# A change to a kernel

A Trainium2 kernel in Tile. Each change is traced through the code before it is run; then its result is given, and at the end why.

## The inputs

From the reference program:

~~~python
D_MODEL = 2048
BATCH = 1
SEQ = 512
DEPTH = 1
SWA_Q_HEADS = 32
SWA_KV_HEADS = 4
SWA_HEAD_DIM = 64
SWA_WINDOW = 128
SWA_BLOCK = 128
ROPE_THETA = 500000.0
ROPE_DIM = SWA_HEAD_DIM // 4
DN_K_HEADS = 16
DN_V_HEADS = 32
DN_HEAD_K = 128
DN_HEAD_V = 128
DN_CONV = 4
DN_CHUNK = 64
EPS = 1e-6
SWA_Q = SWA_Q_HEADS * SWA_HEAD_DIM
SWA_KV = SWA_KV_HEADS * SWA_HEAD_DIM
DN_KEY = DN_K_HEADS * DN_HEAD_K
DN_VAL = DN_V_HEADS * DN_HEAD_V
DN_CONV_CH = 2 * DN_KEY + DN_VAL
IN_SIZES = (SWA_Q, SWA_KV, SWA_KV, SWA_Q, DN_CONV_CH, DN_VAL, DN_V_HEADS, DN_V_HEADS, D_MODEL, D_MODEL)
IN_WIDTH = sum(IN_SIZES)
kernel_name = "hybrid_swa_sink_gated_deltanet_adaln"
_drawn_inputs = setup_inputs
def setup_inputs(seed: int = 0) -> dict:
    key = jax.random.key(seed)
    ks = jax.random.split(key, 20)
    D = D_MODEL
    nrm = jax.random.normal
    x = nrm(ks[0], (BATCH, SEQ, D), jnp.float32)
    c = nrm(ks[1], (BATCH, D), jnp.float32)
    offs = jax.random.randint(ks[2], (BATCH, 1), 0, 4096, dtype=jnp.int32)
    positions = (jnp.arange(SEQ, dtype=jnp.int32)[None, :] + offs).astype(jnp.int32)
    w_ada = nrm(ks[3], (DEPTH, D, 3 * D), jnp.float32) * (0.5 * D ** -0.5)
    b_ada = nrm(ks[4], (DEPTH, 3 * D), jnp.float32) * 0.01
    norm_w = 1.0 + 0.02 * nrm(ks[5], (DEPTH, D), jnp.float32)
    w_in = nrm(ks[6], (DEPTH, D, IN_WIDTH), jnp.float32) * (D ** -0.5)
    q_norm_w = 1.0 + 0.02 * nrm(ks[7], (DEPTH, SWA_HEAD_DIM), jnp.float32)
    k_norm_w = 1.0 + 0.02 * nrm(ks[8], (DEPTH, SWA_HEAD_DIM), jnp.float32)
    sinks = nrm(ks[9], (DEPTH, SWA_Q_HEADS), jnp.float32)
    conv_w = nrm(ks[10], (DEPTH, DN_CONV, DN_CONV_CH), jnp.float32) * 0.5
    a_log = jnp.log(jax.random.uniform(ks[11], (DEPTH, DN_V_HEADS), jnp.float32, 1.0, 16.0))
    dt = jnp.exp(jax.random.uniform(ks[12], (DEPTH, DN_V_HEADS), jnp.float32,
                                    float(np.log(1e-3)), float(np.log(1e-1))))
    dt_bias = dt + jnp.log(-jnp.expm1(-dt))
    dn_norm_w = 1.0 + 0.02 * nrm(ks[13], (DEPTH, DN_HEAD_V), jnp.float32)
    w_o_swa = nrm(ks[14], (DEPTH, SWA_Q, D), jnp.float32) * (SWA_Q ** -0.5)
    w_o_dn = nrm(ks[15], (DEPTH, DN_VAL, D), jnp.float32) * (DN_VAL ** -0.5)
    w_out = nrm(ks[16], (DEPTH, D, D), jnp.float32) * (D ** -0.5)
    return {"x": x, "c": c, "positions": positions, "w_ada": w_ada, "b_ada": b_ada,
            "norm_w": norm_w, "w_in": w_in, "q_norm_w": q_norm_w, "k_norm_w": k_norm_w,
            "sinks": sinks, "conv_w": conv_w, "a_log": a_log, "dt_bias": dt_bias,
            "dn_norm_w": dn_norm_w, "w_o_swa": w_o_swa, "w_o_dn": w_o_dn, "w_out": w_out}
def setup_inputs(seed=0):
    import zlib
    import numpy as np
    out = dict(_drawn_inputs(seed))
    spreads = {}
    factors = {'b_ada': 8.0,
     'norm_w': 8.0,
     'q_norm_w': 8.0,
     'k_norm_w': 8.0,
     'sinks': 8.0,
     'a_log': 2.78,
     'dn_norm_w': 8.0}
    for name, (base, spread) in spreads.items():
        noise = np.random.default_rng([zlib.crc32(name.encode()), seed]).standard_normal(out[name].shape)
        drawn = base * np.exp(spread * noise) if base else spread * noise
        out[name] = __import__('jax').numpy.asarray(drawn.astype(out[name].dtype))
    for name, factor in factors.items():
        out[name] = (out[name] * factor).astype(out[name].dtype)
    return out
~~~

## The kernel

This version passes the check below. Parts that the changes do not touch are left out, as marked.

~~~python
import math
from contextlib import ExitStack
import concourse.bass as bass
import concourse.tile as tile
from concourse import mybir
F32 = mybir.dt.float32
F32R = mybir.dt.float32r
I32 = mybir.dt.int32
AF = mybir.ActivationFunctionType
ALU = mybir.AluOpType
AX = mybir.AxisListType
PSUM = bass.MemoryType.PSUM
DRAM = bass.MemoryType.DRAM
P = 128
T = 512
D = 2048
KT = D // P
NTB = T // P
EPS = 1e-6
KH = 16
VH = 32
QH = 32
HD = 64
# ... lines 24 to 28 left out
NST = 3
STW = 4 * 320 + NST * 4 * P
class Layer:
# ... lines 32 to 38 left out
    def dump(self, name, ap):
        if name in self.dbg:
            self.nc.sync.dma_start(out=self.dbg[name], in_=ap)
    def split(self, hi, lo, src):
        self.nc.scalar.copy(out=hi, in_=src)
        self.nc.vector.tensor_tensor(out=lo, in0=src, in1=hi.bitcast(F32), op=ALU.subtract)
    def rsqrt(self, pool, x, n, tag):
# ... lines 46 to 50 left out
        for _ in range(3):
            nc.vector.scalar_tensor_tensor(out=t, in0=y, scalar=-0.5, in1=y, op0=ALU.mult, op1=ALU.mult)
# ... lines 53 to 74 stand in the diff
    def mm3(self, ps, w, x, first, last):
        nc = self.nc
        (wh, wl), (xh, xl) = w, x
# ... lines 78 to 93 stand in the diff
    def build(self):
        tc, nc, a = self.tc, self.nc, self.a
        with ExitStack() as es:
            self.const = es.enter_context(tc.tile_pool(name="const", bufs=1))
            self.dram = es.enter_context(tc.tile_pool(name="scratch", bufs=1, space=DRAM))
            self.dnc_es = ExitStack()
            self.dnc = self.dnc_es.enter_context(tc.tile_pool(name="dnc", bufs=1, side="right"))
            self.consts()
            self.hpool = es.enter_context(tc.tile_pool(name="h", bufs=1))
            hh = self.hh = self.hpool.tile([P, KT, T], F32R, name="hh")
            hl = self.hl = self.hpool.tile([P, KT, T], F32R, name="hl")
            with ExitStack() as st:
                self.startup(st)
            if self.stop == "startup":
# ... lines 108 to 132 stand in the diff
            self.attention()
# ... lines 134 to 136 left out
    def consts(self):
        nc, a, const = self.nc, self.a, self.const
        def load(name, shape, src, dt=F32):
# ... lines 140 to 152 left out
        self.dnwh = const.tile([P, 1], F32, name="dnwh")
        nc.vector.tensor_scalar(out=self.dnwh, in0=self.dnw, scalar1=0.5, scalar2=None, op0=ALU.mult)
        self.vtok_a = const.tile([P, NTB, 256], F32, name="vtok_a")
    def startup(self, st):
        tc, nc, a, const = self.tc, self.nc, self.a, self.const
        sp = st.enter_context(tc.tile_pool(name="st1", bufs=1))
        pa = st.enter_context(tc.tile_pool(name="st_acc", bufs=1, space=PSUM))
        pt = st.enter_context(tc.tile_pool(name="st_t", bufs=1, space=PSUM))
# ... lines 161 to 163 left out
        s2 = xs.enter_context(tc.tile_pool(name="stx", bufs=2))
        for tb in range(NTB):
            xt = s2.tile([P, D], F32, tag="xt", name="xt")
            nc.sync.dma_start(out=xt, in_=a["x"][tb * P : (tb + 1) * P, :])
            junk = s2.tile([P, D], F32, tag="junk", name="junk", bufs=1)
# ... lines 169 to 180 left out
        s2 = st.enter_context(tc.tile_pool(name="st2", bufs=2))
        ch = sp.tile([P, KT], F32, name="ch")
        nc.vector.tensor_scalar(out=ch, in0=self.cT, scalar1=0.5, scalar2=None, op0=ALU.mult)
        th = sp.tile([P, KT], F32, name="cth")
# ... lines 185 to 220 left out
            scale = sp.tile([P, 4], F32, tag="scale", name="scale", bufs=2)
# ... lines 222 to 256 left out
    def gates(self, sp, pt, bd):
        nc, a, dnc = self.nc, self.a, self.dnc
        S = [P, NTB, VH]
# ... lines 260 to 290 left out
        pg = pt.tile([P, 4, P], F32, tag="misc", name="pg")
# ... lines 292 to 297 left out
        self.kd = dnc.tile(S, F32, name="kd")
# ... lines 299 to 310 left out
        for src, dst in ((G, self.g_rows), (EG, self.eg_rows), (beta, self.b_rows)):
# ... lines 312 to 319 left out
    def conv(self, pool, ps, t, y):
        nc = self.nc
        w = self.convh[:, t, :]
        nc.scalar.activation(y, ps, AF.Copy, scale=w[:, 3:4])
# ... lines 324 to 327 left out
        th = pool.tile([P, T], F32, tag="th", name="th")
        nc.scalar.activation(th, y, AF.Tanh)
        nc.vector.scalar_tensor_tensor(out=y, in0=th, scalar=1.0, in1=y, op0=ALU.add, op1=ALU.mult)
    def deltanet(self):
        tc, nc, a = self.tc, self.nc, self.a
        dram = self.dram
        self.lt_d = dram.tile([2, 2, 16, 4, HD, HD], F32, name="lt_d")
        self.lab_d = dram.tile([VH, HD, 4, HD], F32, name="lab_d")
# ... lines 336 to 338 left out
        self.k_d = dram.tile([KH, P, T], F32, name="k_d")
        self.o_d = dram.tile([VH, P, T], F32, name="o_d")
        with ExitStack() as ps:
            self.pmm = ps.enter_context(tc.tile_pool(name="pmm", bufs=2, space=PSUM))
# ... lines 343 to 384 stand in the diff
        ss = wk.tile([P, NTB], F32, tag="ss", name="ss")
        nc.vector.tensor_scalar(out=ss, in0=pss, scalar1=EPS, scalar2=None, op0=ALU.add)
# ... lines 387 to 418 stand in the diff
        nc.gpsimd.affine_select(
# ... lines 420 to 427 stand in the diff
            s = slice(k2 * HD, (k2 + 1) * HD)
            nc.sync.dma_start(
                out=A[s].rearrange("u j i -> u (j i)"), in_=self.lt_d[b, k2].rearrange("h c j i -> (h c) (j i)")
            )
            nc.sync.dma_start(
                out=bet[s],
                in_=self.b_rows.rearrange("h (c k i) -> k (h c) i", c=4, k=2)[k2, b * HD : (b + 1) * HD, :],
            )
        nb = wk.tile([P, HD], F32, tag="nbet", name="nbet", bufs=1)
# ... lines 437 to 443 stand in the diff
            t = tmp[:, : m * n].rearrange("p (j i) -> p j i", j=m)
            eng.tensor_tensor(
                out=t,
                in0=A[:, m : m + 1, m + 1 :].to_broadcast([P, m, n]),
                in1=A[:, :m, m : m + 1].to_broadcast([P, m, n]),
# ... lines 449 to 455 stand in the diff
            eng.tensor_copy(out=t, in_=A[:HD, :, q * 16 : (q + 1) * 16].rearrange("u j i -> u i j"))
# ... lines 457 to 486 stand in the diff
        nc.sync.dma_start(out=kT, in_=self.kT_d[g])
        sq = wk.tile([P, T], F32, tag="th", name="sq")
        nc.scalar.activation(sq, q, AF.Square)
        pss = self.psm.tile([P, NTB], F32, tag="ss", name="pss")
        for c in range(NTB):
# ... lines 492 to 510 stand in the diff
            qd.append(qe)
            b, hl = h // 16, h % 16
            t = self.tt[h % 4]
            for k2 in range(2):
                s = slice(k2 * HD, (k2 + 1) * HD)
                nc.sync.dma_start(out=t[s, :, s], in_=self.ts_d[b, k2, hl].rearrange("c j i -> j c i"))
# ... lines 517 to 528 stand in the diff
                nc.tensor.matmul(pu[0:HD, e, c, :], lhsT=Y[HD:P, e, c, :], rhs=TT[e][HD:P, c, HD:P], start=True, stop=True)
        for e in range(2):
            nc.vector.tensor_tensor(
                out=TT[e][0:HD, :, HD:P],
                in0=pu[0:HD, e],
# ... lines 534 to 539 stand in the diff
        for c in range(NTB):
            if c:
                pp = self.psc.tile([P, 2, P], F32, tag="sc", name="pp")
                nc.tensor.matmul(pp, lhsT=kT[:, sl(c)], rhs=S, start=True, stop=True)
                r = wk.tile([P, 2, P], F32, tag="r", name="r", bufs=1)
                for e in range(2):
                    nc.vector.scalar_tensor_tensor(
# ... lines 547 to 562 stand in the diff
                    nc.vector.tensor_scalar(
# ... lines 564 to 569 stand in the diff
                if c == 0:
                    nc.vector.tensor_copy(out=Sn, in_=pd)
                else:
                    for e in range(2):
                        nc.vector.scalar_tensor_tensor(
                            out=Sn[:, e, :], in0=S[:, e, :], scalar=self.egl[:, c, 2 * g + e : 2 * g + e + 1],
# ... lines 576 to 594 stand in the diff
                out=ms[:, e, :], in0=osq[:, e, :], scalar=1.0 / P, in1=epsq, op0=ALU.mult, op1=ALU.add
            )
# ... lines 597 to 602 stand in the diff
            nc.vector.tensor_tensor(out=z[e], in0=pt, in1=z[e], op=ALU.mult)
# ... lines 604 to 615 stand in the diff
                for kt in range(KT):
                    raw = wk.tile([P, T], F32, tag="oraw", name="oraw")
# ... lines 618 to 636 stand in the diff
        posi = wk.tile([P, T], I32, tag="r0", name="posi", bufs=1)
        nc.sync.dma_start(out=posi, in_=a["positions"].partition_broadcast(P))
        fr = keep.tile([P, 1], F32, name="freq")
# ... lines 640 to 662 left out
    def rope(self, wk, x):
# ... lines 664 to 669 left out
# ... lines 670 to 685 stand in the diff
            nc.sync.dma_start(out=blk, in_=a["k_blk"])
            mask = keep.tile([P, 2 * P], F32, name="mask")
            nc.sync.dma_start(out=mask, in_=a["k_mask"])
            sink = keep.tile([P, QH], F32, name="sink")
            nc.sync.dma_start(out=sink, in_=a["sinks"].partition_broadcast(P))
            qw = keep.tile([P, 1], F32, name="qw")
            nc.sync.dma_start(out=qw, in_=a["qnw"])
# ... lines 693 to 705 stand in the diff
                    nc.tensor.matmul(pss, lhsT=blk, rhs=sq, start=True, stop=True)
                    ms = rwk.tile([P, T], F32, tag="kms", name="kms")
                    nc.vector.tensor_scalar(out=ms, in0=pss, scalar1=1.0 / HD, scalar2=EPS, op0=ALU.mult, op1=ALU.add)
                    rk = self.rsqrt(rwk, ms, T, "ark")
                    k = rwk.tile([P, T], F32, tag="ak", name="ak")
                    nc.vector.scalar_tensor_tensor(out=k, in0=ps, scalar=kw, in1=rk, op0=ALU.mult, op1=ALU.mult)
                    self.rope(rwk, k)
                    for e in range(2):
                        d = keep.tile([P, T], F32, name=f"kd{2 * t + e}")
# ... lines 715 to 737 stand in the diff
            for tb in range(NTB):
                nc.tensor.matmul(
                    pss[:, tb, 2 * p : 2 * p + 2], lhsT=sq[:, tb * P : (tb + 1) * P], rhs=blk[:, 0 : HD + 1 : HD],
# ... lines 741 to 743 left out
            qs.append(q)
        ss = wk.tile([P, NTB * 8], F32, tag="ss", name="ss")
        nc.vector.tensor_scalar(
# ... lines 747 to 759 stand in the diff
            isl = slice(i * P, (i + 1) * P)
            r = rs[:, i, :]
            mx = wk.tile([P, 8], F32, tag="mx", name="mx")
            sm = {}
            for pp in range(2):
                for e in range(2):
                    b = slice(e * HD, (e + 1) * HD)
                    ps = self.psS.tile([P, 2, 2 * P], F32, tag="S", name="S")
                    t = wk.tile([P, 2, 2 * P], F32, tag="sm", name="sm", bufs=5)
                    for j in range(2):
# ... lines 770 to 773 left out
                        sm[2 * (2 * pp + j) + e] = t[:, j, :]
                    nc.vector.tensor_tensor(
                        out=t[:, :, k0:], in0=ps[:, :, k0:], in1=mask[:, k0:].unsqueeze(1).to_broadcast([P, 2, nk]),
                        op=ALU.add,
# ... lines 778 to 783 stand in the diff
            es = wk.tile([P, 8], F32, tag="es", name="es")
            nc.vector.tensor_tensor(out=es, in0=sk, in1=mx, op=ALU.subtract)
            nc.scalar.activation(es, es, AF.Exp)
            nc.vector.tensor_scalar(out=mx, in0=mx, scalar1=-1.0, scalar2=None, op0=ALU.mult)
            den = wk.tile([P, 8], F32, tag="den", name="den")
            for h in range(8):
                t = sm[h][:, k0:]
                nc.scalar.activation(
                    t, t, AF.Exp, scale=r[:, h : h + 1], bias=mx[:, h : h + 1], accum_out=den[:, h : h + 1]
                )
            nc.vector.tensor_tensor(out=den, in0=den, in1=es, op=ALU.add)
            nc.vector.reciprocal(out=den, in_=den)
# ... lines 796 to 801 stand in the diff
                for kb in kbs:
# ... lines 803 to 805 left out
                    if kb:
# ... lines 807 to 834 stand in the diff
            for cg in range(4):
# ... lines 836 to 842 stand in the diff
                        kt = 4 * u + kk
                        for tb in range(NTB):
                            tsl = slice(tb * P, (tb + 1) * P)
                            self.mm3(pss[tb], (yh[:, kt, tsl], yl[:, kt, tsl]), (hi[:, s], lo[:, s]), kt == 0, kt == KT - 1)
                for tb in range(NTB):
# ... lines 848 to 850 left out
# ... lines 851 to 876 stand in the diff
# ... lines 877 to 912 left out
    half = 8
# ... lines 914 to 925 left out
    blk = (n[:, None] // HD == n[None, :] // HD).astype(np.float32)
# ... lines 927 to 950 left out
~~~

## The check

Each version is built for the chip and then run in the instruction-level simulator with its race detector on. The run must end, and the outputs must be finite and agree with the reference within bounds. A version can fail by a data race, a semaphore race, a deadlock, NaN or inf, wrong values, a read of memory that it has not written, or a refusal by the build. The simulator fills memory that was never written with NaN and refuses most reads of bytes that still belong to an earlier tile. Tile gives a tile its slot at its first write; tiles of one tag take their slots in the order in which the code first writes them, while other ready work may be reordered; a deadlock over slots is found when the kernel is built.

## Change 1, to the kernel above

~~~diff
--- before.py
+++ after.py
@@ -53,22 +53,70 @@
             nc.vector.tensor_tensor(out=t, in0=t, in1=x, op=ALU.mult)
             nc.vector.scalar_tensor_tensor(out=y, in0=t, scalar=1.5, in1=y, op0=ALU.add, op1=ALU.mult)
         return y
+    def beside(self, gen, rate=1.0, queue="dn"):
+        self.side.setdefault(queue, []).append([gen, rate, 0.0])
+    def pump(self):
+        for q in list(self.side.values()):
+            if not q:
+                continue
+            q[0][2] += q[0][1]
+            while q and q[0][2] >= 1.0:
+                q[0][2] -= 1.0
+                if next(q[0][0], True):
+                    q.pop(0)
+    def launch(self, f):
+        f()
+        yield
+    def drain(self, queue):
+        for gen, _, _ in self.side.get(queue, []):
+            for _ in gen:
+                pass
+        self.side[queue] = []
+    def plan(self):
+        a, jobs = self.a, []
+        wi = lambda name, t: jobs.append((name, a["w_ch"][t]))
+        for g in range(NST, KH):
+            wi(f"k{g}", 16 + g)
+        for j in range(KT):
+            wi(f"mb{j}", 96 + j)
+        for g in range(KH):
+            wi(f"q{g}", g)
+            for e in (2 * g, 2 * g + 1):
+                wi(f"v{e}", 32 + e)
+            for e in (2 * g, 2 * g + 1):
+                wi(f"z{e}", 64 + e)
+        ma = lambda r: [wi(f"ma{j}", 146 + j) for j in r]
+        ma(range(0, 3))
+        for half in range(2):
+            jobs += [(f"od{half}_{j}", a["w_od"][half, j]) for j in range(KT)]
+            ma(range(3 + 2 * half, 5 + 2 * half))
+        for t in range(2):
+            wi(f"ak{t}", 128 + t)
+        for n in range(4):
+            for j in range(4):
+                wi(f"aq{4 * n + j}", 112 + 4 * n + j)
+            for j in range(4):
+                wi(f"ag{4 * n + j}", 130 + 4 * n + j)
+        ma(range(7, 16))
+        jobs += [(f"os{j}", a["w_os"][j]) for j in range(KT)]
+        jobs += [(f"out{c}_{u}", a["w_out"][c, u]) for c in range(4) for u in range(4)]
+        self.jobs, self.ready, self.fetched, self.used = jobs, [], 0, 0
     def fetch(self, upto):
         nc = self.nc
         while self.fetched < min(upto, len(self.jobs)):
-            src, n = self.jobs[self.fetched]
-            raw = self.wraw.tile([P, n], F32, tag="raw", name="raw")
+            src = self.jobs[self.fetched][1]
+            raw = self.wraw.tile([P, 2048], F32, tag="raw", name="raw")
             nc.sync.dma_start(out=raw, in_=src)
             parts = []
-            for o in range(0, n, 1024):
-                w = min(1024, n - o)
-                hi = self.whl.tile([P, w], F32R, tag="whi", name="whi")
-                lo = self.whl.tile([P, w], F32R, tag="wlo", name="wlo")
-                self.split(hi, lo, raw[:, o : o + w])
+            for o in range(0, 2048, 1024):
+                hi = self.whl.tile([P, 1024], F32R, tag="whi", name="whi")
+                lo = self.whl.tile([P, 1024], F32R, tag="wlo", name="wlo")
+                self.split(hi, lo, raw[:, o : o + 1024])
                 parts.append((hi, lo))
             self.ready.append(parts)
             self.fetched += 1
-    def weights(self):
+    def weights(self, name):
+        assert self.jobs[self.used][0] == name, (self.jobs[self.used][0], name)
         self.fetch(self.used + 2)
         self.used += 1
         return self.ready.pop(0)
@@ -78,16 +126,22 @@
         nc.tensor.matmul(ps, lhsT=wh, rhs=xh, start=first, stop=False)
         nc.tensor.matmul(ps, lhsT=wh, rhs=xl, start=False, stop=False)
         nc.tensor.matmul(ps, lhsT=wl, rhs=xh, start=False, stop=last)
-    def channel_tile(self, xh, xl, n=1, k0=0):
+    def channel_tile(self, name, xh=None, xl=None):
+        xh, xl = (self.hh, self.hl) if xh is None else (xh, xl)
         ps = self.pmm.tile([P, T], F32, tag="mm", name="mm")
-        for u in range(n):
-            parts = self.weights()
-            for kt in range(16):
-                hi, lo = parts[kt // 8]
-                s = slice((kt % 8) * P, (kt % 8) * P + P)
-                k = k0 + u * 16 + kt
-                self.mm3(ps, (hi[:, s], lo[:, s]), (xh[:, k, :], xl[:, k, :]), u == 0 and kt == 0, u == n - 1 and kt == 15)
+        parts = self.weights(name)
+        for kt in range(KT):
+            hi, lo = parts[kt // 8]
+            s = slice((kt % 8) * P, (kt % 8) * P + P)
+            self.mm3(ps, (hi[:, s], lo[:, s]), (xh[:, kt, :], xl[:, kt, :]), kt == 0, kt == KT - 1)
+            if kt % 2:
+                self.pump()
         return ps
+    def merge_gate(self, name, j, dst):
+        ps = self.channel_tile(f"{name}{j}")
+        th = self.gwk.tile([P, T], F32, tag="mth", name="mth")
+        self.nc.scalar.activation(th, ps, AF.Tanh, scale=0.5)
+        self.nc.sync.dma_start(out=dst[j], in_=th)
     def transpose4(self, dst, src_cols):
         for c in range(4):
             self.nc.tensor.transpose(dst[:, c * P : (c + 1) * P], src_cols(c), self.ident)
@@ -108,25 +162,19 @@
                 return
             self.wraw = es.enter_context(tc.tile_pool(name="wraw", bufs=2))
             self.whl = es.enter_context(tc.tile_pool(name="whl", bufs=3))
-            self.jobs, self.ready, self.fetched, self.used = [], [], 0, 0
-            wi = a["w_ch"]
-            self.jobs += [(wi[16 + g], 2048) for g in range(NST, KH)]
-            for g in range(KH):
-                self.jobs += [(wi[g], 2048), (wi[32 + 2 * g], 2048), (wi[33 + 2 * g], 2048), (wi[64 + 2 * g], 2048), (wi[65 + 2 * g], 2048)]
-            self.jobs += [(a["w_od"][0, j], 2048) for j in range(KT)]
-            for j in range(KT):
-                self.jobs += [(a["w_od"][1, j], 2048), (wi[96 + j], 2048)]
-            self.jobs += [(wi[128 + j], 2048) for j in range(2)]
-            for n in range(4):
-                self.jobs += [(wi[112 + 4 * n + j], 2048) for j in range(4)]
-                self.jobs += [(wi[130 + 4 * n + j], 2048) for j in range(4)]
-            self.jobs += [(wi[146 + j], 2048) for j in range(KT)]
-            self.jobs += [(a["w_os"][j], 2048) for j in range(KT)]
-            self.jobs += [(a["w_out"][c, u], 2048) for c in range(4) for u in range(4)]
+            self.gwk = es.enter_context(tc.tile_pool(name="gwk", bufs=1))
+            self.ma_d = self.dram.tile([KT, P, T], F32, name="ma_d")
+            self.mb_d = self.dram.tile([KT, P, T], F32, name="mb_d")
+            self.ao_d = self.dram.tile([KT, P, T], F32, name="ao_d")
+            self.yb_d = self.dram.tile([KT, P, T], F32, name="yb_d")
+            self.side = {}
+            self.plan()
             self.deltanet()
             self.dnc_es.close()
             if self.stop == "deltanet":
                 return
+            gp = es.enter_context(tc.tile_pool(name="gp", bufs=1, reuse_waits="tile"))
+            self.gate_bc = gp.tile([P, D], F32, name="gate_bc")
             self.branch_b()
             if self.stop == "branch_b":
                 return
@@ -343,42 +391,51 @@
             self.ptp = ps.enter_context(tc.tile_pool(name="ptp", bufs=2, space=PSUM))
             self.psm = ps.enter_context(tc.tile_pool(name="psm", bufs=1, space=PSUM))
             self.psc = ps.enter_context(tc.tile_pool(name="psc", bufs=3, space=PSUM))
-            solve = None
+            sol = ps.enter_context(tc.tile_pool(name="sol", bufs=1, side="right"))
             with ExitStack() as sa:
                 wk = sa.enter_context(tc.tile_pool(name="dnA", bufs=2))
                 for g in range(KH):
                     if g < NST:
                         y = self.kst[g]
                     else:
-                        ps_k = self.channel_tile(self.hh, self.hl)
-                        y = wk.tile([P, T], F32, tag="y", name="y")
+                        ps_k = self.channel_tile(f"k{g}")
+                        y = wk.tile([P, T], F32, tag="y", name="y", bufs=3)
                         self.conv(wk, ps_k, 16 + g, y)
-                    self.keys(wk, g, y)
-                    if g == 8:
-                        solve = self.solve(wk, 0, nc.vector)
-                    if solve:
-                        self.step(solve, 16)
-                self.step(solve, 1000)
+                    self.beside(self.keys(wk, g, y))
+                    if g == 7:
+                        self.beside(self.launch(lambda: self.beside(self.solve(sol, 0), 0.4, "solve")))
+                for j in range(2):
+                    self.merge_gate("mb", j, self.mb_d)
+                self.drain("dn")
+            self.beside(self.solve(sol, 1), 0.4, "solve")
+            for q in self.side["solve"]:
+                q[1] = 0.6
             with ExitStack() as sb:
-                wk = sb.enter_context(tc.tile_pool(name="dnB", bufs=2))
+                wk = sb.enter_context(tc.tile_pool(name="dnB", bufs=2, reuse_waits="tile"))
                 self.tt = []
                 for n in range(4):
                     t = wk.tile([P, NTB, P], F32, tag=f"tt{n}", name=f"tt{n}", bufs=1)
                     nc.gpsimd.memset(t[HD:P, :, 0:HD], 0.0)
                     self.tt.append(t)
-                solve = self.solve(wk, 1, nc.gpsimd)
+                for j in range(2, KT):
+                    self.merge_gate("mb", j, self.mb_d)
+                for q in self.side["solve"]:
+                    q[1] = 0.25
                 for g in range(KH):
-                    self.step(solve, 10 if g < 7 else 1000)
+                    if g == 7:
+                        self.drain("solve")
                     self.heads(wk, g)
+                for j in range(3):
+                    self.merge_gate("ma", j, self.ma_d)
+                self.drain("dn")
         self.dump("o", self.o_d)
-    def step(self, gen, n):
-        for _ in range(n):
-            if next(gen, True):
-                return
     def keys(self, wk, g, y):
         nc = self.nc
         sq = wk.tile([P, T], F32, tag="sq", name="sq")
         nc.scalar.activation(sq, y, AF.Square)
+        E = [self.decay(wk, 2 * g + e) for e in range(2)]
+        yield
+        yield
         pss = self.psm.tile([P, NTB], F32, tag="ss", name="pss")
         for c in range(NTB):
             nc.tensor.matmul(pss[:, c : c + 1], lhsT=sq[:, c * P : (c + 1) * P], rhs=self.ones[:, 0:1], start=True, stop=True)
@@ -387,32 +444,36 @@
         rk = self.rsqrt(wk, ss, NTB, "rk")
         pt = self.ptp.tile([P, T], F32, tag="tp", name="ptk")
         self.transpose4(pt, lambda c: y[:, c * P : (c + 1) * P])
+        yield
         k = wk.tile([P, NTB, P], F32, tag="k", name="k")
         nc.vector.tensor_tensor(
             out=k, in0=pt.rearrange("p (c d) -> p c d", c=4), in1=rk.unsqueeze(2).to_broadcast([P, NTB, P]), op=ALU.mult
         )
         nc.sync.dma_start(out=self.k_d[g], in_=k.rearrange("p c d -> p (c d)"))
+        yield
+        yield
         pt = self.ptp.tile([P, T], F32, tag="tp", name="ptkT")
         self.transpose4(pt, lambda c: k[:, c, :])
         kT = wk.tile([P, T], F32, tag="kT", name="kT")
         nc.scalar.copy(out=kT, in_=pt)
         nc.sync.dma_start(out=self.kT_d[g], in_=kT)
+        yield
+        yield
         pk = self.ptp.tile([P, NTB, P], F32, tag="tp", name="pkk")
         for c in range(NTB):
             sl = slice(c * P, (c + 1) * P)
             nc.tensor.matmul(pk[:, c, :], lhsT=kT[:, sl], rhs=kT[:, sl], start=True, stop=True)
         for e in range(2):
             h = 2 * g + e
-            E = wk.tile([P, NTB, P], F32, tag="E", name="E", bufs=3)
-            self.decay(wk, h, E)
-            nc.vector.tensor_tensor(out=E, in0=pk, in1=E, op=ALU.mult)
+            nc.vector.tensor_tensor(out=E[e], in0=pk, in1=E[e], op=ALU.mult)
             b, hl = h // 16, h % 16
             for k2 in range(2):
                 s = slice(k2 * HD, (k2 + 1) * HD)
-                nc.sync.dma_start(out=self.lt_d[b, k2, hl].rearrange("c j i -> j c i"), in_=E[s, :, s])
-            nc.sync.dma_start(out=self.lab_d[h], in_=E[0:HD, :, HD:P])
-    def decay(self, wk, h, E):
-        nc = self.nc
+                nc.sync.dma_start(out=self.lt_d[b, k2, hl].rearrange("c j i -> j c i"), in_=E[e][s, :, s])
+            nc.sync.dma_start(out=self.lab_d[h], in_=E[e][0:HD, :, HD:P])
+    def decay(self, wk, h):
+        nc = self.nc
+        E = wk.tile([P, NTB, P], F32, tag="E", name="E", bufs=4)
         nc.sync.dma_start(out=E.rearrange("p c i -> p (c i)"), in_=self.g_rows[h].partition_broadcast(P))
         ng = self.neg_g[:, :, h].unsqueeze(2).to_broadcast([P, NTB, P])
         nc.gpsimd.tensor_tensor(out=E, in0=E, in1=ng, op=ALU.add)
@@ -420,8 +481,10 @@
             out=E, in_=E, pattern=[[0, NTB], [1, P]], compare_op=ALU.is_ge, fill=NEG, base=0, channel_multiplier=-1
         )
         nc.scalar.activation(E, E, AF.Exp)
-    def solve(self, wk, b, eng):
-        nc = self.nc
+        return E
+    def solve(self, wk, b):
+        nc = self.nc
+        eng = nc.vector
         A = wk.tile([P, HD, HD], F32, tag="A", name="A", bufs=1)
         bet = wk.tile([P, HD], F32, tag="bet", name="bet", bufs=1)
         for k2 in range(2):
@@ -437,7 +500,7 @@
         eng.tensor_scalar(out=nb, in0=bet, scalar1=-1.0, scalar2=None, op0=ALU.mult)
         eng.tensor_tensor(out=A, in0=A, in1=nb.unsqueeze(1).to_broadcast([P, HD, HD]), op=ALU.mult)
         eng.memset(A.rearrange("u j i -> u (j i)")[:, 0 : HD * HD : HD + 1], 1.0)
-        yield False
+        yield
         for m in range(1, HD - 1):
             n = HD - 1 - m
             tmp = wk.tile([P, 1024], F32, tag="atmp", name="atmp", bufs=1)
@@ -449,7 +512,7 @@
                 op=ALU.mult,
             )
             eng.tensor_tensor(out=A[:, :m, m + 1 :], in0=A[:, :m, m + 1 :], in1=t, op=ALU.add)
-            yield False
+            yield
         for q in range(4):
             tmp = wk.tile([P, 1024], F32, tag="atmp", name="atmp", bufs=1)
             t = tmp.rearrange("p (i j) -> p i j", j=HD)[:HD]
@@ -457,30 +520,48 @@
             nc.sync.dma_start(
                 out=self.ta_d[b].rearrange("h c i j -> (h c) (i j)")[:, q * 1024 : (q + 1) * 1024], in_=tmp[:HD]
             )
-            yield False
+            yield
         eng.tensor_tensor(out=A, in0=A, in1=bet.unsqueeze(2).to_broadcast([P, HD, HD]), op=ALU.mult)
         for k2 in range(2):
             s = slice(k2 * HD, (k2 + 1) * HD)
             nc.sync.dma_start(
                 out=self.ts_d[b, k2].rearrange("h c j i -> (h c) (j i)"), in_=A[s].rearrange("u j i -> u (j i)")
             )
-        yield False
+        yield
     def heads(self, wk, g):
         nc = self.nc
         sl = lambda c: slice(c * P, (c + 1) * P)
-        psq = self.channel_tile(self.hh, self.hl)
+        psq = self.channel_tile(f"q{g}")
         q = wk.tile([P, T], F32, tag="y", name="yq", bufs=3)
         self.conv(wk, psq, g, q)
-        v = []
+        ys, z = [], []
         for e in range(2):
-            psv = self.channel_tile(self.hh, self.hl)
+            psv = self.channel_tile(f"v{2 * g + e}")
             y = wk.tile([P, T], F32, tag="y", name="yv", bufs=3)
             self.conv(wk, psv, 32 + 2 * g + e, y)
+            ys.append(y)
+        self.beside(self.scan(wk, g, q, ys, z))
+        for e in range(2):
+            psz = self.channel_tile(f"z{2 * g + e}")
+            zh = wk.tile([P, T], F32, tag="z", name="zh", bufs=2)
+            nc.scalar.activation(zh, psz, AF.Copy, scale=self.dnwh)
+            th = wk.tile([P, T], F32, tag="th", name="zth")
+            nc.scalar.activation(th, psz, AF.Tanh, scale=0.5)
+            nc.vector.scalar_tensor_tensor(out=zh, in0=th, scalar=1.0, in1=zh, op0=ALU.add, op1=ALU.mult)
+            z.append(zh)
+    def scan(self, wk, g, q, ys, z):
+        nc = self.nc
+        sl = lambda c: slice(c * P, (c + 1) * P)
+        M = [self.decay(wk, 2 * g + e) for e in range(2)]
+        yield
+        v = []
+        for e, y in enumerate(ys):
             pt = self.ptp.tile([P, T], F32, tag="tp", name="ptv")
             self.transpose4(pt, lambda c: y[:, sl(c)])
             vt = wk.tile([P, NTB, P], F32, tag="vt", name="vt", bufs=3)
             nc.scalar.copy(out=vt.rearrange("p c d -> p (c d)"), in_=pt)
             v.append(vt)
+            yield
         k = wk.tile([P, NTB, P], F32, tag="k", name="k")
         nc.sync.dma_start(out=k.rearrange("p c d -> p (c d)"), in_=self.k_d[g])
         kT = wk.tile([P, T], F32, tag="kT", name="kT")
@@ -492,19 +573,17 @@
             nc.tensor.matmul(pss[:, c : c + 1], lhsT=sq[:, sl(c)], rhs=self.ones[:, 0:1], start=True, stop=True)
         epsq = wk.tile([P, NTB], F32, tag="epsq", name="epsq")
         nc.vector.tensor_scalar(out=epsq, in0=pss, scalar1=EPS, scalar2=EPS * P, op0=ALU.add, op1=ALU.mult)
+        yield
         pqk = self.ptp.tile([P, NTB, P], F32, tag="tp", name="pqk")
         for c in range(NTB):
             nc.tensor.matmul(pqk[:, c, :], lhsT=kT[:, sl(c)], rhs=q[:, sl(c)], start=True, stop=True)
-        M, qd, TT = [], [], []
+        qd, TT = [], []
         ta = wk.tile([P, 2, NTB, HD], F32, tag="ta", name="ta", bufs=1)
         lab = wk.tile([P, 2, NTB, HD], F32, tag="lab", name="lab", bufs=1)
         for e in range(2):
             h = 2 * g + e
-            E = wk.tile([P, NTB, P], F32, tag="E", name="E", bufs=3)
-            self.decay(wk, h, E)
-            nc.vector.tensor_tensor(out=E, in0=pqk, in1=E, op=ALU.mult)
-            M.append(E)
-            qe = wk.tile([P, NTB, P], F32, tag="qe", name="qe", bufs=3)
+            nc.vector.tensor_tensor(out=M[e], in0=pqk, in1=M[e], op=ALU.mult)
+            qe = wk.tile([P, NTB, P], F32, tag="qe", name="qe", bufs=2)
             qf = qe.rearrange("p c i -> p (c i)")
             nc.sync.dma_start(out=qf, in_=self.eg_rows[h].partition_broadcast(P))
             nc.gpsimd.tensor_tensor(out=qf, in0=qf, in1=q, op=ALU.mult)
@@ -517,12 +596,15 @@
             nc.sync.dma_start(out=ta[0:HD, e], in_=self.ta_d[b, hl].rearrange("c i j -> i c j"))
             nc.sync.dma_start(out=lab[0:HD, e], in_=self.lab_d[h])
             TT.append(t)
+        yield
+        yield
         py = self.ptp.tile([P, 2, NTB, HD], F32, tag="tp", name="py")
         for e in range(2):
             for c in range(NTB):
                 nc.tensor.matmul(py[HD:P, e, c, :], lhsT=lab[0:HD, e, c, :], rhs=ta[0:HD, e, c, :], start=True, stop=True)
         Y = wk.tile([P, 2, NTB, HD], F32, tag="Y", name="Y", bufs=1)
         nc.vector.tensor_copy(out=Y[HD:P], in_=py[HD:P])
+        yield
         pu = self.ptp.tile([P, 2, NTB, HD], F32, tag="tp", name="pu")
         for e in range(2):
             for c in range(NTB):
@@ -534,6 +616,7 @@
                 in1=self.neg_beta[0:HD, :, 2 * g + e].unsqueeze(2).to_broadcast([HD, NTB, HD]),
                 op=ALU.mult,
             )
+        yield
         osb = wk.tile([P, 2, NTB, P], F32, tag="osb", name="osb", bufs=1)
         osq = wk.tile([P, 2, NTB], F32, tag="osq", name="osq")
         S = None
@@ -547,16 +630,22 @@
                         out=r[:, e, :], in0=pp[:, e, :], scalar=self.neg_eg[:, c, 2 * g + e : 2 * g + e + 1],
                         in1=v[e][:, c, :], op0=ALU.mult, op1=ALU.add,
                     )
+                yield
             pv = self.psc.tile([P, 2, P], F32, tag="sc", name="pv")
             for e in range(2):
                 nc.tensor.matmul(pv[:, e, :], lhsT=TT[e][:, c, :], rhs=r[:, e, :] if c else v[e][:, c, :], start=True, stop=True)
             vn = wk.tile([P, 2, P], F32, tag="vn", name="vn", bufs=2)
             nc.scalar.copy(out=vn, in_=pv)
+            yield
             po = self.psc.tile([P, 2, P], F32, tag="sc", name="po")
             for e in range(2):
                 if c:
                     nc.tensor.matmul(po[:, e, :], lhsT=qd[e][:, c, :], rhs=S[:, e, :], start=True, stop=False)
                 nc.tensor.matmul(po[:, e, :], lhsT=M[e][:, c, :], rhs=vn[:, e, :], start=c == 0, stop=True)
+            nc.scalar.copy(out=osb[:, :, c, :], in_=po)
+            for e in range(2):
+                junk = wk.tile([P, P], F32, tag="junk", name="junk", bufs=1)
+                nc.scalar.activation(junk, po[:, e, :], AF.Square, accum_out=osq[:, e, c : c + 1])
             if c < NTB - 1:
                 vs = wk.tile([P, 2, P], F32, tag="vs", name="vs", bufs=1)
                 for e in range(2):
@@ -564,6 +653,7 @@
                         out=vs[:, e, :], in0=vn[:, e, :], scalar1=self.kd[:, c, 2 * g + e : 2 * g + e + 1],
                         scalar2=None, op0=ALU.mult,
                     )
+                yield
                 pd = self.psc.tile([P, 2, P], F32, tag="sc", name="pd")
                 nc.tensor.matmul(pd, lhsT=k[:, c, :], rhs=vs, start=True, stop=True)
                 Sn = wk.tile([P, 2, P], F32, tag="S", name="S", bufs=2)
@@ -576,19 +666,10 @@
                             in1=pd[:, e, :], op0=ALU.mult, op1=ALU.add,
                         )
                 S = Sn
-            nc.scalar.copy(out=osb[:, :, c, :], in_=po)
-            for e in range(2):
-                junk = wk.tile([P, P], F32, tag="junk", name="junk", bufs=1)
-                nc.scalar.activation(junk, po[:, e, :], AF.Square, accum_out=osq[:, e, c : c + 1])
-        z = []
-        for e in range(2):
-            psz = self.channel_tile(self.hh, self.hl)
-            zh = wk.tile([P, T], F32, tag="z", name="zh", bufs=3)
-            nc.scalar.activation(zh, psz, AF.Copy, scale=self.dnwh)
-            th = wk.tile([P, T], F32, tag="th", name="zth")
-            nc.scalar.activation(th, psz, AF.Tanh, scale=0.5)
-            nc.vector.scalar_tensor_tensor(out=zh, in0=th, scalar=1.0, in1=zh, op0=ALU.add, op1=ALU.mult)
-            z.append(zh)
+                yield
+        yield
+        while len(z) < 2:
+            yield
         ms = wk.tile([P, 2, NTB], F32, tag="ms", name="ms")
         for e in range(2):
             nc.vector.scalar_tensor_tensor(
@@ -597,6 +678,9 @@
         ro = self.rsqrt(wk, ms.rearrange("p e c -> p (e c)"), 2 * NTB, "ro")
         of = osb.rearrange("p e c d -> p (e c) d")
         nc.gpsimd.tensor_tensor(out=of, in0=of, in1=ro.unsqueeze(2).to_broadcast([P, 2 * NTB, P]), op=ALU.mult)
+        yield
+        yield
+        yield
         for e in range(2):
             pt = self.ptp.tile([P, T], F32, tag="tp", name="pto")
             self.transpose4(pt, lambda c: osb[:, e, c, :])
@@ -604,12 +688,12 @@
             nc.sync.dma_start(out=self.o_d[2 * g + e], in_=z[e])
     def branch_b(self):
         tc, nc, a = self.tc, self.nc, self.a
-        self.yb_d = self.dram.tile([KT, P, T], F32, name="yb_d")
         with ExitStack() as es:
             self.pmm = es.enter_context(tc.tile_pool(name="pmmb", bufs=4, space=PSUM))
             pg = es.enter_context(tc.tile_pool(name="pgate", bufs=1, space=PSUM))
-            wk = es.enter_context(tc.tile_pool(name="bwk", bufs=2))
-            op = es.enter_context(tc.tile_pool(name="bo", bufs=1))
+            op = es.enter_context(tc.tile_pool(name="bo", bufs=1, reuse_waits="tile"))
+            wk = es.enter_context(tc.tile_pool(name="bwk", bufs=2, reuse_waits="tile"))
+            self.beside(self.gate(wk, pg), 0.2, "gate")
             oh = op.tile([P, KT, T], F32R, name="oh")
             ol = op.tile([P, KT, T], F32R, name="ol")
             for half in range(2):
@@ -618,19 +702,20 @@
                     nc.sync.dma_start(out=raw, in_=self.o_d[half * KT + kt])
                     self.split(oh[:, kt, :], ol[:, kt, :], raw)
                 for j in range(KT):
-                    ps = self.channel_tile(oh, ol)
+                    ps = self.channel_tile(f"od{half}_{j}", oh, ol)
                     y = wk.tile([P, T], F32, tag="yb", name="yb", bufs=3)
                     if half == 0:
                         nc.scalar.copy(out=y, in_=ps)
-                        nc.sync.dma_start(out=self.yb_d[j], in_=y)
-                        continue
-                    nc.sync.dma_start(out=y, in_=self.yb_d[j])
-                    nc.vector.tensor_tensor(out=y, in0=ps, in1=y, op=ALU.add)
-                    pm = self.channel_tile(self.hh, self.hl)
-                    th = wk.tile([P, T], F32, tag="bth", name="bth", bufs=1)
-                    nc.scalar.activation(th, pm, AF.Tanh, scale=0.5)
-                    nc.vector.scalar_tensor_tensor(out=y, in0=th, scalar=1.0, in1=y, op0=ALU.add, op1=ALU.mult)
+                    else:
+                        nc.sync.dma_start(out=y, in_=self.yb_d[j])
+                        th = wk.tile([P, T], F32, tag="bth", name="bth")
+                        nc.sync.dma_start(out=th, in_=self.mb_d[j])
+                        nc.vector.tensor_tensor(out=y, in0=ps, in1=y, op=ALU.add)
+                        nc.vector.scalar_tensor_tensor(out=y, in0=th, scalar=1.0, in1=y, op0=ALU.add, op1=ALU.mult)
                     nc.sync.dma_start(out=self.yb_d[j], in_=y)
+                for j in range(2):
+                    self.merge_gate("ma", 3 + 2 * half + j, self.ma_d)
+            self.drain("gate")
         self.dump("yb", self.yb_d)
     def rope_tables(self, wk, keep):
         nc, a = self.nc, self.a
@@ -670,16 +755,13 @@
         nc.vector.tensor_tensor(out=x, in0=x, in1=t, op=ALU.add)
     def attention(self):
         tc, nc, a = self.tc, self.nc, self.a
-        self.ma_d = self.dram.tile([KT, P, T], F32, name="ma_d")
         with ExitStack() as es:
             self.pmm = es.enter_context(tc.tile_pool(name="pmma", bufs=2, space=PSUM))
             self.ptp = es.enter_context(tc.tile_pool(name="ptpa", bufs=2, space=PSUM))
             self.psS = es.enter_context(tc.tile_pool(name="pS", bufs=2, space=PSUM))
             self.psm = es.enter_context(tc.tile_pool(name="psma", bufs=1, space=PSUM))
             self.psO = es.enter_context(tc.tile_pool(name="pO", bufs=1, space=PSUM))
-            keep = es.enter_context(tc.tile_pool(name="akeep", bufs=1))
-            wk = es.enter_context(tc.tile_pool(name="awk", bufs=2))
-            ao = keep.tile([P, KT, T], F32, name="ao")
+            keep = es.enter_context(tc.tile_pool(name="akeep", bufs=1, reuse_waits="tile"))
             rot = self.rot = keep.tile([P, P], F32, name="rot")
             nc.sync.dma_start(out=rot, in_=a["k_rot"])
             blk = keep.tile([P, P], F32, name="blk")
@@ -693,13 +775,13 @@
             kw = keep.tile([P, 1], F32, name="kw")
             nc.sync.dma_start(out=kw, in_=a["knw"])
             with ExitStack() as er:
-                rwk = er.enter_context(tc.tile_pool(name="rwk", bufs=1))
+                rwk = er.enter_context(tc.tile_pool(name="rwk", bufs=1, reuse_waits="tile"))
                 self.rope_tables(rwk, keep)
             kd = []
             with ExitStack() as er:
-                rwk = er.enter_context(tc.tile_pool(name="kwk", bufs=1))
+                rwk = er.enter_context(tc.tile_pool(name="kwk", bufs=1, reuse_waits="tile"))
                 for t in range(2):
-                    ps = self.channel_tile(self.hh, self.hl)
+                    ps = self.channel_tile(f"ak{t}")
                     sq = rwk.tile([P, T], F32, tag="sq", name="ksq")
                     nc.scalar.activation(sq, ps, AF.Square)
                     pss = self.ptp.tile([P, T], F32, tag="tp", name="kss")
@@ -715,23 +797,24 @@
                         for b in range(2):
                             nc.sync.dma_start(out=d[b * HD : (b + 1) * HD], in_=k[e * HD : (e + 1) * HD])
                         kd.append(d)
+            wk = es.enter_context(tc.tile_pool(name="awk", bufs=2, reuse_waits="tile"))
             for n in range(4):
-                self.group(wk, ao, kd[n], n, blk, mask, sink, qw)
-            for j in range(KT):
-                ps = self.channel_tile(self.hh, self.hl)
-                th = wk.tile([P, T], F32, tag="th", name="mth", bufs=1)
-                nc.scalar.activation(th, ps, AF.Tanh, scale=0.5)
-                nc.sync.dma_start(out=self.ma_d[j], in_=th)
-            self.dump("ao", ao)
+                self.group(wk, kd[n], n, blk, mask, sink, qw)
+            for j in range(7, KT):
+                self.merge_gate("ma", j, self.ma_d)
+            self.drain("dn")
+            self.dump("ao", self.ao_d)
             for kt in range(KT):
-                self.split(self.hh[:, kt, :], self.hl[:, kt, :], ao[:, kt, :])
-    def group(self, wk, ao, kd, n, blk, mask, sink, qw):
+                raw = wk.tile([P, T], F32, tag="q", name="aoraw", bufs=9)
+                nc.sync.dma_start(out=raw, in_=self.ao_d[kt])
+                self.split(self.hh[:, kt, :], self.hl[:, kt, :], raw)
+    def group(self, wk, kd, n, blk, mask, sink, qw):
         nc = self.nc
         qs = []
         pss = self.psm.tile([P, NTB, 8], F32, tag="ss", name="qss")
         for p in range(4):
-            ps = self.channel_tile(self.hh, self.hl)
-            q = wk.tile([P, T], F32, tag="q", name="aq", bufs=5)
+            ps = self.channel_tile(f"aq{4 * n + p}")
+            q = wk.tile([P, T], F32, tag="q", name="aq", bufs=9)
             nc.scalar.activation(q, ps, AF.Copy, scale=qw)
             sq = wk.tile([P, T], F32, tag="rt", name="qsq", bufs=1)
             nc.scalar.activation(sq, ps, AF.Square)
@@ -747,13 +830,17 @@
             out=ss, in0=pss.rearrange("p t h -> p (t h)"), scalar1=HD * EPS, scalar2=None, op0=ALU.add
         )
         rs = self.rsqrt(wk, ss, NTB * 8, "rq").rearrange("p (t h) -> p t h", h=8)
-        sg = wk.tile([P, 4, T], F32, tag="sg", name="sg", bufs=1)
+        sg = wk.tile([P, 4, T], F32, tag="sg", name="sg", bufs=2)
         for p in range(4):
-            ps = self.channel_tile(self.hh, self.hl)
+            ps = self.channel_tile(f"ag{4 * n + p}")
             th = wk.tile([P, T], F32, tag="th", name="gth", bufs=1)
             nc.scalar.activation(sg[:, p, :], ps, AF.Copy, scale=0.5)
             nc.scalar.activation(th, ps, AF.Tanh, scale=0.5)
             nc.vector.scalar_tensor_tensor(out=sg[:, p, :], in0=th, scalar=1.0, in1=sg[:, p, :], op0=ALU.add, op1=ALU.mult)
+        self.beside(self.attend(wk, kd, n, mask, sink, qs, rs, sg))
+    def attend(self, wk, kd, n, mask, sink, qs, rs, sg):
+        nc = self.nc
+        ao = wk.tile([P, 4, T], F32, tag="ao", name="ao")
         for i in range(NTB):
             k0 = 0 if i else P
             nk = 2 * P - k0
@@ -778,6 +865,7 @@
                     )
                     c = 4 * pp + e
                     nc.vector.tensor_reduce(out=mx[:, c : c + 3 : 2], in_=t[:, :, k0:], axis=AX.X, op=ALU.max)
+                    yield
             sk = sink[:, 8 * n : 8 * n + 8]
             nc.vector.tensor_tensor(out=mx, in0=mx, in1=r, op=ALU.mult)
             nc.vector.tensor_tensor(out=mx, in0=mx, in1=sk, op=ALU.max)
@@ -796,6 +884,8 @@
             for h in range(8):
                 t = sm[h][:, k0:]
                 nc.gpsimd.tensor_scalar(out=t, in0=t, scalar1=den[:, h : h + 1], scalar2=None, op0=ALU.mult)
+            for _ in range(5):
+                yield
             po = self.psO.tile([P, 4, P], F32, tag="O", name="O")
             kbs = [0, 1] if i else [1]
             for e in range(2):
@@ -807,28 +897,31 @@
                         nc.scalar.copy(out=pT, in_=pt)
                     else:
                         nc.vector.tensor_copy(out=pT, in_=pt)
+                    yield
                     nc.tensor.matmul(
                         po[e * HD : (e + 1) * HD].rearrange("d p t -> d (p t)"),
                         lhsT=self.vtok_a[:, i - 1 + kb, n * HD : (n + 1) * HD], rhs=pT,
                         start=kb == kbs[0], stop=kb == kbs[-1],
                     )
-            nc.vector.tensor_tensor(out=ao[:, 4 * n : 4 * n + 4, isl], in0=po, in1=sg[:, :, isl], op=ALU.mult)
+            nc.vector.tensor_tensor(out=ao[:, :, isl], in0=po, in1=sg[:, :, isl], op=ALU.mult)
+        for p in range(4):
+            nc.sync.dma_start(out=self.ao_d[4 * n + p], in_=ao[:, p, :])
     def finish(self):
         tc, nc, a = self.tc, self.nc, self.a
         with ExitStack() as es:
             self.pmm = es.enter_context(tc.tile_pool(name="pmmf", bufs=2, space=PSUM))
             pf = es.enter_context(tc.tile_pool(name="pfo", bufs=1, space=PSUM))
-            yp = es.enter_context(tc.tile_pool(name="fy", bufs=1))
-            wk = es.enter_context(tc.tile_pool(name="fwk", bufs=2))
+            yp = es.enter_context(tc.tile_pool(name="fy", bufs=1, reuse_waits="tile"))
+            wk = es.enter_context(tc.tile_pool(name="fwk", bufs=2, reuse_waits="tile"))
             yh = yp.tile([P, KT, T], F32R, name="yh")
             yl = yp.tile([P, KT, T], F32R, name="yl")
-            gate = self.gate(wk, yp, pf)
+            gate = self.gate_bc
             for j in range(KT):
                 m = wk.tile([P, T], F32, tag="m", name="m")
                 nc.sync.dma_start(out=m, in_=self.ma_d[j])
                 yb = wk.tile([P, T], F32, tag="yb", name="yb")
                 nc.sync.dma_start(out=yb, in_=self.yb_d[j])
-                ps = self.channel_tile(self.hh, self.hl)
+                ps = self.channel_tile(f"os{j}")
                 nc.vector.scalar_tensor_tensor(out=m, in0=m, scalar=1.0, in1=ps, op0=ALU.add, op1=ALU.mult)
                 nc.vector.tensor_tensor(out=m, in0=m, in1=yb, op=ALU.add)
                 self.split(yh[:, j, :], yl[:, j, :], m)
@@ -836,7 +929,7 @@
                 csl = slice(cg * T, (cg + 1) * T)
                 pss = [pf.tile([P, T], F32, tag=f"o{tb}", name=f"po{tb}") for tb in range(NTB)]
                 for u in range(4):
-                    parts = self.weights()
+                    parts = self.weights(f"out{cg}_{u}")
                     for kk in range(4):
                         hi, lo = parts[kk // 2]
                         s = slice((kk % 2) * T, (kk % 2) * T + T)
@@ -851,26 +944,29 @@
                     nc.vector.tensor_tensor(out=o, in0=pss[tb], in1=gate[:, csl], op=ALU.mult)
                     nc.gpsimd.tensor_tensor(out=o, in0=o, in1=x, op=ALU.add)
                     nc.sync.dma_start(out=self.out[tb * P : (tb + 1) * P, csl], in_=o)
-    def gate(self, wk, keep, pp):
+    def gate(self, wk, pp):
         nc, a = self.nc, self.a
-        acc = keep.tile([P, D], F32, name="gacc")
+        acc = self.gate_bc
         for kt in range(KT):
             w = wk.tile([P, D], F32, tag="gw", name="gw", bufs=1)
             nc.sync.dma_start(out=w, in_=a["w_ada_gate"][kt])
+            yield
             s = self.sc[:, kt : kt + 1]
             if kt == 0:
                 nc.vector.tensor_scalar(out=acc, in0=w, scalar1=s, scalar2=None, op0=ALU.mult)
             else:
                 nc.vector.scalar_tensor_tensor(out=acc, in0=w, scalar=s, in1=acc, op0=ALU.mult, op1=ALU.add)
+            yield
         b = wk.tile([P, D], F32, tag="gw", name="gb", bufs=1)
         nc.sync.dma_start(out=b, in_=a["b_gate"].partition_broadcast(P))
+        yield
         for c in range(4):
             sl = slice(c * T, (c + 1) * T)
-            ps = pp.tile([P, T], F32, tag=f"o{c}", name="pgate")
+            ps = pp.tile([P, T], F32, tag="g", name="pgate")
             nc.tensor.matmul(ps, lhsT=self.ones, rhs=acc[:, sl], start=True, stop=True)
             nc.vector.tensor_tensor(out=acc[:, sl], in0=ps, in1=b[:, sl], op=ALU.add)
+            yield
         nc.vector.tensor_scalar(out=acc, in0=acc, scalar1=0.5, scalar2=None, op0=ALU.mult)
-        return acc
 def layout(i):
     import numpy as np
     f = lambda x: np.ascontiguousarray(x)
~~~

### Trace

1. The hunks in order:
   - Adds `beside`, `pump`, `launch`, `drain` and `plan`. `fetch` now uses fixed 2048-wide jobs, and `weights` asserts names.
   - `channel_tile` pumps on odd `kt`, 8 times per tile. `merge_gate` uses pool `gwk`.
   - `build` adds `gwk`, four DRAM scratch tiles, and `gp`/`gate_bc`.
   - `deltanet` adds right-side pool `sol`. The solves move to a queue, and mb and ma gates are placed as filler.
   - `keys`, `decay`, `solve`, `heads` and `scan` become generators or feed them. Tag counts change: `y` 3, `E` 4, `z` 2, `qe` 2.
   - `branch_b` runs `gate` beside the projections, PSUM tag `g`.
   - `attention` splits into `group` and `attend`: `q` 9, `sg` 2, `ao` 2, and output through `ao_d`.
   - `finish` reads `gate_bc`. Several pools gain `reuse_waits="tile"`.

2. Does the job list match consumption, given the assert?
   - Plan order is k3..k15, mb0..15, then q,v,v,z,z per g, ma0..2, od0 (16), ma3,4, od1 (16), ma5,6, ak0,1, four rounds of aq×4 and ag×4, ma7..15, os, out.
   - The code calls k3..15, mb0,1, mb2..15, heads, ma0..2, od half, `3 + 2 * half + j`, ak, the groups, ma7..15, os, out. These are identical.
   - Offsets 16, 96, 32, 64, 146, 128, 112 and 130 equal the removed list's. This closes.

3. Generator accounting for `keys`. There are seven yields, so eight `next` calls, and a channel tile gives eight pumps at rate 1.0.
   - Keys 0..2 queue without a tile, so tile g=3 runs keys 0 and the lag is three.
   - When y(g) is first written, the unfinished ones are g-2, g-1 and g: three slots, `bufs=3`.
   - `launch` yields `None`, which is falsy, so it costs two pumps. In tile 11 only six steps of keys(8) run before y(11) needs y(8)'s slot.
   - Does an unread y(8) block it? `transpose4` of y(8) is in the third step, so its last read is already issued. The slot closes.
   - `E` takes two of four, and the queue runs its generators one after another. `drain("dn")` finishes all keys before `dnA` closes.

4. Is `lt_d` complete when the solves read it?
   - `launch` stands behind keys(7), the last writer of heads 0..15, so solve 0 reads finished rows.
   - Solve 1 is queued after the drain, when heads 16..31 are written.
   - Both use `A` with `bufs=1` in `sol`. Solve 1's first step runs only after solve 0 is popped, so the single slot is not held by an unfinished predecessor.

5. Is `ta_d`/`ts_d` written before `scan` reads it?
   - Solve needs 1+62+4+1 yields, 69 calls.
   - After the launch there are 7+32+16 = 55 pumps at 0.4, about 22 steps. Then 14 mb tiles give 112 pumps at 0.6, about 67 more.
   - Solve 0 ends about 79 pumps into that stretch, before heads(0).
   - Solve 1 is drained at g=7, and `b = h // 16` becomes 1 only at g=8. No unwritten DRAM is read.

6. `scan` against the tags of `heads`. Its yields are 1+2+1+2+1+1, chunks 3+4+4+2, one, then three: 25, so 26 calls.
   - It gets 16 pumps in the z tiles of g and 24 in q, v, v of g+1, so it ends two pumps into v0 of g+1.
   - z(g+1) comes later, so `z` with two slots has no waiting writer whose reader is traced behind it.
   - yq(g+1) arrives after 24 steps. q's last read (`qf`) is in step 5, so `y` is free too.
   - `while len(z) < 2` is reached past step 20, while z is full after 16 pumps and the z tail. The last scan gets 16 pumps plus ma0..2's 24, then the drain.
   - Could a ring of waits form through `whi`? `fetch` of the next job waits for the first half of the present tile, and pumped PE work sits in that half. It depends on ACT and DVE work which is ready and may be issued ahead of the waiting split; no data edge from the pumped work to that split exists.

7. PSUM. Deltanet keeps 2+2+1+3 = 8 banks. `pt` of `keys` crosses one yield with two `tp` slots, and no second generator in those queues takes `tp`. The chunk-loop accumulation groups each close within one step. The Trainium skill's PSUM page says a first matmul clears bits in its own bank and quadrants; projection and filler matmuls land in `pmm` banks and the pumped ones in other pools' banks, so an open projection group is not cleared by pumped work. Branch_b uses 4+1 banks.

8. `gate`: 37 yields, 38 calls. Branch_b gives 2×18×8 = 288 pumps at 0.2, about 57, and then drains. `gate_bc` is written whole at kt 0 by `tensor_scalar`, accumulated, and finished before `finish`. `gw` with one slot is written in one step and read in the next, so each successor follows its reader. `self.sc` and `self.ones` were already read after `dnc_es.close()`.

9. `attend`: i=0 yields 4+5+2 = 11, the others 13, total 50, so 51 calls; a group gives 64 pumps.
   - attend(n) therefore ends in the seventh tile of group n+1. Meanwhile 4+4 `q` tiles live in 9 slots, and two `sg` in two.
   - `rs` of n+1 appears while rs(n) is read; it needs two slots. `rsqrt`'s allocation lines are left out, while the pool default is 2.
   - `sm` uses four of five per i. `po` spans yields, but the next `po` follows its reader. `pss` in `psm` is touched by `group` alone.
   - `ao_d` is written at each attend's end, and the drain precedes `aoraw`. hh/hl are overwritten after ma15 in trace order.

10. Space in branch_b, bytes: hh/hl 65536, wraw 16384, whl 24576, gwk 2048, gate_bc 8192, oh/ol 65536, bwk 4096+6144+4096+8192 = 22528: 204800. The Trainium skill's SBUF page gives about 208 KiB usable, leaving about 8,000 for `const`. `vtok_a` takes 4096; identity, ones and conv weights at 512+512+1024 bring it to 6144, if those are all in `const`. The unseen constants must fit about 2 KiB. Attention comes to roughly 116736 + 14.5 KB keep + 70 KB awk + const, also under. In dnB, z and qe each drop a slot, E gains one, and gwk is added: net zero.

11. No fault follows from the printed lines. The riskiest new access is z(g+1) into two slots, closed by the 26-call count of `scan` against 40 pumps; the remaining doubts are the branch_b space sum and the unseen `rsqrt` slots. A pass is the forecast.

Verdict before the run: it passes the check (chance of passing: 77 in 100).

### Result

The version passed the check.

## Why change 1 passed

A near version produced NaN or inf:

~~~text
NonfiniteError: lt_d_1049 has 98304 nan elements, 37.5%
~~~

From that version to this one:

~~~diff
--- before.py
+++ after.py
@@ -57,5 +57,5 @@
         self.side.setdefault(queue, []).append([gen, rate, 0.0])
     def pump(self):
-        for q in self.side.values():
+        for q in list(self.side.values()):
             if not q:
                 continue
@@ -65,4 +65,7 @@
                 if next(q[0][0], True):
                     q.pop(0)
+    def launch(self, f):
+        f()
+        yield
     def drain(self, queue):
         for gen, _, _ in self.side.get(queue, []):
@@ -401,5 +404,5 @@
                     self.beside(self.keys(wk, g, y))
                     if g == 7:
-                        self.beside(self.solve(sol, 0), 0.4, "solve")
+                        self.beside(self.launch(lambda: self.beside(self.solve(sol, 0), 0.4, "solve")))
                 for j in range(2):
                     self.merge_gate("mb", j, self.mb_d)
~~~

The place most easily broken is the first step of solve 0. It loads `self.lt_d[b, k2]` for heads 0 to 15, and the last of those rows are written at the end of `keys` for g=7. The solve runs on its own queue, so issue order across queues must be forced. `self.beside(self.launch(lambda: self.beside(self.solve(sol, 0), 0.4, "solve")))` places the launch behind keys 7 on the `dn` queue, so the solve does not exist until keys 0 to 7 are finished. `list(self.side.values())` lets that launch add the `solve` key while `pump` iterates.

The near version queued the solve directly at g=7. Tiles 3 to 7 had by then finished keys 0 to 4. At 0.4 per pump its first step falls on the third pump of tile 8, before keys 5 reaches its writes in the eighth call. Keys 5, 6 and 7, heads 10 to 15, were unwritten: 6 × 4 × 64 × 64 = 98304 elements of the 262144 in one `lt_d[b, k2]`, exactly the 37.5% in the message.

The rule comes from the code: generators on separate queues have no order except through the pumps and `drain`. The message confirms it.

On a chip. No chip run of this version is shown, and a pass in the simulator leaves that open.

The trace in hindsight. The forecast was right. Step 4 decided it: "`launch` stands behind keys(7), the last writer of heads 0..15". Step 3 prices the launch's two pumps correctly. The recount agrees: 8 calls for `keys`, 69 for `solve`, 26 for `scan`, 38 for `gate`, 51 for `attend`, and 204800 bytes in branch_b.

Not examined: that `launch` adds a dictionary key during `pump`, which the `list(...)` copy makes safe. Step 11 ranked the `z` slots above the launch, which the near run shows to be the more fragile place.

Step 9's `rsqrt` slots and step 10's constants rested on left-out lines; step 6's ring through `whi` rested on free reordering. The pass settles all three for the build and the simulator.

To carry over. When work moves to generators on separate, rate-driven queues, find for each DRAM reader the pump at which its first step is issued and check that every writer of those rows has finished by then. A consumer is safe when it is launched from behind its last producer on the same queue.
